# A change to a kernel

A Trainium2 kernel in Tile. Each change is traced through the code before it is run; then its result is given, and at the end why.

## The inputs

From the reference program:

~~~python
D_MODEL = 1024
BATCH = 1
SEQ = 512
DEPTH = 1
N_HEADS = 8
N_KV_HEADS = 2
HEAD_DIM = 64
GQA_GROUP = N_HEADS // N_KV_HEADS
ATTN_DIM = N_HEADS * HEAD_DIM
KV_DIM = N_KV_HEADS * HEAD_DIM
WINDOW = 128
ATTN_BLOCK = 128
ROT_DIM = HEAD_DIM // 4
ROPE_THETA = 500000.0
CONV_DIM = D_MODEL // 2
CONV_WIDTH = 3
SPLIT_SIZES = (ATTN_DIM, KV_DIM, KV_DIM, CONV_DIM, CONV_DIM, CONV_DIM, D_MODEL, D_MODEL)
PROJ_WIDTH = sum(SPLIT_SIZES)
SPLIT_POINTS = tuple(int(v) for v in np.cumsum(SPLIT_SIZES)[:-1])
N_GROUPS = 4
EXPERTS_PER_GROUP = 8
N_EXPERTS = N_GROUPS * EXPERTS_PER_GROUP
TOP_K = 2
D_FF_EXPERT = D_MODEL // 4
MOE_BLOCK = 128
NORM_EPS = 1e-6
MASK_VALUE = -1e30
DEPTH_2 = 2
GRID_W = 64
Q_BLOCK = 128
ROPE_THETA_2 = 10000.0
EPS = 1e-6
A_HEADS = 8
A_KV_HEADS = 2
B_HEADS = 8
B_Q_RANK = 384
B_KV_RANK = 256
B_NOPE = 64
B_ROPE = 32
B_V = 64
C_HEADS = 16
C_WIN_ROWS = 8
C_WIN_COLS = 16
D_FF = 4 * D_MODEL
A_Q = A_HEADS * HEAD_DIM
A_KV = A_KV_HEADS * HEAD_DIM
def setup_inputs(seed=0):
    out = dict(first_inputs(seed))
    for name, value in second_inputs(seed + 1).items():
        if name != "x":
            out[name + "_2"] = value
    return out
def setup_inputs(seed=0):
    import zlib
    import numpy as np
    out = dict(_drawn_inputs(seed))
    spreads = {}
    factors = {'q_norm_g': 7.567,
     'k_norm_g': 8.0,
     'attn_sink': 8.0,
     'b_router_group': 7.907,
     'b_router_expert': 5.142,
     'norm_mix_2': 4.155,
     'ev_a_q_norm_2': 8.0,
     'ev_a_k_norm_2': 8.0,
     'ev_b_q_norm_2': 8.0,
     'ev_b_kv_norm_2': 8.0,
     'od_rpb_2': 7.115}
    for name, (base, spread) in spreads.items():
        noise = np.random.default_rng([zlib.crc32(name.encode()), seed]).standard_normal(out[name].shape)
        drawn = base * np.exp(spread * noise) if base else spread * noise
        out[name] = __import__('jax').numpy.asarray(drawn.astype(out[name].dtype))
    for name, factor in factors.items():
        out[name] = (out[name] * factor).astype(out[name].dtype)
    return out
~~~

## The kernel

This version passes the check below. Parts that the changes do not touch are left out, as marked.

~~~python
from contextlib import ExitStack
import numpy as np
import concourse.bass as bass
import concourse.tile as tile
from concourse import mybir
F32 = mybir.dt.float32
F32R = mybir.dt.float32r
BF = mybir.dt.bfloat16
I32 = mybir.dt.int32
AF = mybir.ActivationFunctionType
OP = mybir.AluOpType
AX = mybir.AxisListType
T = 512
D = 1024
NB = 8
EPS = 1e-6
NEG = -1e30
NRAW = 3
NSPL = 4
SPL = 512
class Core:
    def __init__(self, ctx, tc, aps):
        self.tc, self.nc, self.a = tc, tc.nc, aps
        self.ctx = ctx
        self.const = ctx.enter_context(tc.tile_pool(name="const", bufs=1))
        self.slab = ctx.enter_context(tc.tile_pool(name="slab", bufs=1))
        self.wp = ctx.enter_context(tc.tile_pool(name="wp", bufs=1))
        self.tmp = ctx.enter_context(tc.tile_pool(name="tmp", bufs=1))
        self.ps = ctx.enter_context(tc.tile_pool(name="ps", bufs=1, space=bass.MemoryType.PSUM))
        self.dram = ctx.enter_context(tc.tile_pool(name="dr", bufs=1, space=bass.MemoryType.DRAM))
# ... lines 31 to 37 stand in the diff
        self.side = []
        self.due = []
        self.ratio = 1.0
        self.raw = {}
        self.spl = {}
    def add_job(self, ap, blocks, split=True, ring=0):
        j = len(self.jobs)
        self.jobs.append((ap, ring))
        gs, off = [], 0
        for w, n in blocks:
            if not split:
                gs.append((off, w * n, w))
                off += w * n
                continue
            while n:
                k = min(n, SPL // w)
                gs.append((off, w * k, w))
                off += w * k
                n -= k
        for i, (o, n, w) in enumerate(gs):
            self.groups.append((j, o, n, w, split, i == len(gs) - 1))
    def _dma(self):
        while self.n_dma < len(self.jobs):
            ap, ring = self.jobs[self.n_dma]
# ... lines 62 to 71 stand in the diff
        del self.raw[j]
        self.rings[self.jobs[j][1]][2] -= 1
        self._dma()
    def _split(self, upto):
        nc = self.nc
        while self.n_split < len(self.groups) and self.n_split <= upto:
            j, off, n, w, split, last = self.groups[self.n_split]
            if not split or j not in self.raw:
                break
            r = self.raw[j][:, off:off + n]
            h = self.wp.tile([128, SPL], F32R, name="wh", tag="wh", bufs=NSPL)
            l = self.wp.tile([128, SPL], F32R, name="wl", tag="wl", bufs=NSPL)
            nc.scalar.copy(h[:, :n], r)
# ... lines 85 to 89 left out
    def blk_w(self, ahead=NSPL - 1):
        g = self.cur
        j, off, n, w, split, last = self.groups[g]
# ... lines 93 to 102 left out
    def take_raw(self):
        j = self.groups[self.cur][0]
        self.cur += 1
        self.n_split = self.cur
        self._dma()
        return j, self.raw[j]
    def mark(self, label):
        pass
    def pool(self, es, name, side="left"):
        return es.enter_context(self.tc.tile_pool(name=name, bufs=1, side=side, reuse_waits="tile"))
    def bank(self, tag="acc"):
        bufs = {"acc": 2, "S": 3, "T": 2, "O": 1}[tag]
        return self.ps.tile([128, 512], F32, name="ps" + tag, tag=tag, bufs=bufs)
    def t512(self, dt=F32, tag="t", bufs=7, pool=None):
        return (pool or self.tmp).tile([128, 512], dt, name=tag, tag=tag, bufs=bufs)
    def run(self, main):
        n = 0.0
        for _ in main:
# ... lines 121 to 129 left out
    def later(self, n, f):
        self.due.append([n, f])
# ... lines 132 to 143 left out
    def mm3(self, acc, wh, wl, xh, xl, first, last):
        nc = self.nc
        nc.tensor.matmul(acc, wh, xh, start=first, stop=False)
        nc.tensor.matmul(acc, wh, xl, start=False, stop=False)
        nc.tensor.matmul(acc, wl, xh, start=False, stop=last)
    def block(self, nk, xh, xl, acc, first=True, last=True, x0=0):
        for k in range(nk):
            wh, wl = self.blk_w()
            self.mm3(acc[:wh.shape[1]], wh, wl, xh[:, x0 + k], xl[:, x0 + k],
                     first and k == 0, last and k == nk - 1)
            yield
    def split(self, src, h, l, scale=None):
        nc = self.nc
        if scale is None:
            nc.scalar.copy(h, src)
            nc.vector.tensor_sub(l, src, h)
        else:
            nc.scalar.activation(h, src, AF.Copy, scale=scale)
            nc.vector.scalar_tensor_tensor(l, src, scale, h, op0=OP.mult, op1=OP.subtract)
# ... lines 163 to 168 left out
        for _ in range(3):
# ... lines 170 to 173 left out
    def few(self, shape, dt=F32):
# ... lines 175 to 180 left out
    def norm_tokens(self, s, n=D):
        t = self.bank("T")
        self.token_sums(s, self.ones[:, 0:1], 1, t, 0)
        a = self.few((4,))
        self.nc.vector.tensor_scalar(a, t[:, :4], 1.0 / n, EPS, op0=OP.mult, op1=OP.add)
        r = self.tmp.tile([128, 4], F32, name="rcol", tag="rcol", bufs=3)
        self.nc.vector.tensor_copy(r, self.rsqrt(a, (4,)))
        return r
# ... lines 189 to 192 left out
    def row_tile(self, cols):
        out = self.tmp.tile([128, T], F32, name="rstd", tag="rstd", bufs=1)
        t = self.bank("T")
        self.rows(cols, t)
        self.nc.scalar.copy(out, t)
        return out
    def norm_begin(self, g0):
        H = self.slab.tile([128, NB, T], F32R, name="xh", tag="H")
        L = self.slab.tile([128, NB, T], F32R, name="xl", tag="L")
        s = self.tmp.tile([128, T], F32, name="ss", tag="ss", bufs=1)
        def done(d, xd):
            self.split(xd, H[:, d], L[:, d], self.gains[:, g0 + d:g0 + d + 1])
            self.square(s, xd, d)
        return H, L, s, done
    def square(self, s, x, d):
        if d == 0:
            self.nc.scalar.activation(s, x, AF.Square)
        else:
            q = self.t512()
            self.nc.scalar.activation(q, x, AF.Square)
            self.nc.gpsimd.tensor_add(s, s, q)
GAINS = dict(norm1=0, norm2=8, mix0=16, mix1=24, ffn0=32, ffn1=40, final=48, q=56, k=57, aq=58, ak=59,
             bq=60, bkv=63, convw=65, convb=77, sink=81)
NGAIN = 89
def setup(c):
    nc, a = c.nc, c.a
    c.gains = c.const.tile([128, NGAIN], F32, name="gains")
# ... lines 220 to 222 left out
    c.ident, c.ones, c.blk = cst[:, 0:128], cst[:, 128:256], cst[:, 256:384]
# ... lines 224 to 228 left out
def ffn(c, X, H, L, s, finish):
    nc = c.nc
    c.mark("ffn")
    with c.tc.tile_pool(name="ffn", bufs=1, reuse_waits="tile") as pool:
        us = {}
        st = {}
        def evac(acc, uh, ul):
            r = c.t512()
            r2 = c.t512()
            u = c.t512()
            nc.scalar.activation(r, acc, AF.Relu)
            nc.gpsimd.tensor_mul(r2, r, st["r2"])
# ... lines 241 to 248 left out
            st["r2"] = c.row_tile(st["q"])
# ... lines 250 to 262 left out
        def down(ch):
            uh, ul = us.pop(ch)
            for d in range(NB):
                acc = c.bank()
                yield from c.block(FC, uh, ul, acc)
                nc.vector.tensor_add(X[:, d], acc, X[:, d])
                if ch == 7:
                    finish(d)
# ... lines 271 to 278 left out
def final_norm(c, X, s, out):
    nc = c.nc
    c.mark("final")
    rstd = c.row_tile(c.norm_tokens(s))
    g0 = GAINS["final"]
# ... lines 284 to 296 left out
def lay_ffn(up, down):
    u = blocks(up, 32, 8).transpose(2, 1, 0, 3).reshape(32, 128, 1024)
    dn = blocks(down, 8, 32)
    jobs = []
# ... lines 301 to 311 left out
class Heads:
    def __init__(self, c, n, cos, sin, mask):
        self.c, self.n, self.cos, self.sin, self.mask = c, n, cos, sin, mask
        self.bank = c.bank("O")
    def take(self, acc, g, b, write):
# ... lines 317 to 319 left out
        nc.scalar.activation(z, acc, AF.Copy, scale=g)
# ... lines 321 to 323 left out
        def turn():
            t1 = c.t512()
            t2 = c.t512()
            nc.vector.stream_shuffle(t2, z, self.mask)
            nc.gpsimd.tensor_mul(t1, z, self.cos)
            nc.gpsimd.tensor_mul(t2, t2, self.sin)
            c.later(5, lambda: add(t1, t2))
        def add(t1, t2):
# ... lines 332 to 335 left out
    def scales(self, rcol):
        c, nc = self.c, self.c.nc
        n = 2 * self.n
        r2 = c.few((4,))
# ... lines 340 to 355 left out
def v_tokens(c, acc, V, rcol):
# ... lines 357 to 359 left out
    def turn():
        t = c.bank("T")
        for i in range(4):
            nc.tensor.transpose(t[:, i * 128:i * 128 + 128], vz[:, i * 128:i * 128 + 128], c.ident)
        nc.vector.tensor_mul(V, t.rearrange("p (i f) -> p i f", f=128), rcol[:, :, None].to_broadcast([128, 4, 128]))
# ... lines 365 to 380 left out
def pairs_attn(c, units, scores, scale, pv, sink=None, lag=2, ready=None):
# ... lines 382 to 385 left out
    def s_step(n):
# ... lines 387 to 393 left out
        src, w = scores(u, hh, i, nm, p)
        nc.scalar.activation(p[:, :w], src, AF.Exp, bias=nm, scale=scale(u, hh, i), accum_out=d["sm"][:, i, hh:hh + 1])
        d["p"][hh, i] = p
    def t_step(n):
# ... lines 398 to 406 left out
        src = t[:, :128 * len(kbs)].rearrange("p (a b) -> p a b", b=128)
# ... lines 408 to 413 left out
    def f_step(u):
# ... lines 415 to 417 left out
            e = c.at.tile([128, 4, 2], F32, name="es", tag="es", bufs=2)
# ... lines 419 to 421 left out
        rs = c.at.tile([128, 4, 2], F32, name="rs", tag="rs", bufs=2)
# ... lines 423 to 429 left out
        rb = c.t512()
# ... lines 431 to 450 left out
def w_jobs(c):
# ... lines 452 to 456 left out
    for j in range(4):
        c.add_job(a["w_in_g"][j], [(128, 16)])
    for j in range(2):
        c.add_job(a["w_ap"][j], [(128, 16)])
    for j in range(4):
        c.add_job(a["w_out"][j], [(128, 16)])
WSWAP = list(range(8, 16)) + list(range(8)) + list(range(16, 32))
class WindowPV:
    def __init__(self, c, V, vcol, oh, ol, bufs):
        self.c, self.V, self.vcol, self.oh, self.ol, self.bufs = c, V, vcol, oh, ol, bufs
# ... lines 467 to 469 left out
        return self.c.at.tile([128, 2, 12, 128], F32, name="pt", tag="pt", bufs=self.bufs)
# ... lines 471 to 473 left out
    def run(self, u, pt, o):
        nc = self.c.nc
        for kb in range(4):
            q = self.kbs(kb)
            for hh in range(2):
                v = self.vcol(u, hh)
                nc.tensor.matmul(o[64 * hh:64 * hh + 64, q[0] * 128:q[-1] * 128 + 128],
                                 self.V[:, kb, v:v + 64],
                                 pt[:, hh, 3 * kb + q[0] - kb + 1:3 * kb + q[-1] - kb + 2, :],
                                 start=kb == 0, stop=kb == 3, skip_group_check=True)
            yield
    def out(self, u, o, rb):
        t = self.c.t512()
        self.c.nc.vector.tensor_mul(t, o, rb)
        self.c.split(t, self.oh[:, u], self.ol[:, u])
class FullPV(WindowPV):
    def kbs(self, i):
        return range(4)
    def alloc(self, u):
        return self.c.slab.tile([128, 2, 4, T], F32, name="pt", tag="X")
    def dst(self, pt, hh, i):
        return pt[:, hh, :, i * 128:i * 128 + 128]
    def run(self, u, pt, o):
        for kb in range(4):
            for hh in range(2):
                v = self.vcol(u, hh)
# ... lines 500 to 506 stand in the diff
    H, L, s, done = c.norm_begin(GAINS["norm1"])
    xin = c.slab.tile([128, NB, T], F32, name="xin", tag="X")
    for d in range(NB):
        nc.sync.dma_start(xin[:, d], a["xT"][:, d])
        if d == 3:
            c._dma()
    for d in range(NB):
        done(d, xin[:, d])
    es1, es2, es3 = ExitStack(), ExitStack(), ExitStack()
    pool2 = c.pool(es1, "win2", "right")
    qst = pool2.tile([128, 4, 2, T], F32R, name="qst")
    oh, ol = qst[:, :, 0], qst[:, :, 1]
    chl = pool2.tile([128, 8, T], F32R, name="chl", tag="sga")
    ch, cl = chl[:, :4], chl[:, 4:]
    mg = c.slab.tile([128, NB, T], F32, name="mg", tag="X")
# ... lines 522 to 532 left out
    nc.vector.tensor_scalar(nsink, G[:, GAINS["sink"]:GAINS["sink"] + 8], -1.0, None, op0=OP.mult)
    st = {}
    def scores(u, hh, i, nm, sm):
# ... lines 536 to 539 left out
        p = c.bank("S")
        for part in range(2):
            nc.tensor.matmul(p[:, :w], qst[:, u, hh, i * 128:i * 128 + 128],
                             kst[:, kv, part, lo * 128:hi * 128 + 128], start=part == 0, stop=part == 1)
        m0 = (lo - i + 1) * 128
        nc.vector.tensor_tensor_reduce(out=sm[:, :w], in0=p[:, :w], in1=wm[:, m0:m0 + w], scale=1.0,
                                       scalar=-3e38, op0=OP.add, op1=OP.max, accum_out=nm)
        nc.vector.tensor_scalar(nm, nm, st["nf"][:, i, h:h + 1], nsink[:, h:h + 1], op0=OP.mult, op1=OP.min)
# ... lines 548 to 554 left out
    def evac(acc, out=None):
        z = c.t512(tag="z2", bufs=4, pool=pool2) if out is None else out
        nc.vector.tensor_mul(z, acc, st["rstd"])
# ... lines 558 to 562 left out
        st["rstd"] = c.row_tile(st["rcol"])
# ... lines 564 to 574 left out
    def main():
# ... lines 576 to 588 left out
        for j in range(4):
            zs = []
            for m in range(3):
                acc = c.bank()
                yield from c.block(8, H, L, acc)
                zs.append(evac(acc))
                if m == 1:
                    u = c.t512()
                    cv = c.t512()
                    nc.gpsimd.tensor_mul(u, zs[0], zs[1])
                    cw = lambda t: G[:, GAINS["convw"] + 4 * t + j:GAINS["convw"] + 4 * t + j + 1]
                    nc.scalar.activation(cv, u, AF.Identity, bias=G[:, GAINS["convb"] + j:GAINS["convb"] + j + 1],
                                         scale=cw(1))
                    nc.vector.scalar_tensor_tensor(cv[:, 1:], u[:, :T - 1], cw(0), cv[:, 1:], op0=OP.mult, op1=OP.add)
                    nc.vector.scalar_tensor_tensor(cv[:, :T - 1], u[:, 1:], cw(2), cv[:, :T - 1], op0=OP.mult, op1=OP.add)
            co = c.t512()
            nc.gpsimd.tensor_mul(co, cv, zs[2])
            c.split(co, ch[:, j], cl[:, j])
        for d in range(NB):
            acc = c.bank()
            yield from c.block(8, H, L, acc)
            z = evac(acc)
            nc.scalar.activation(z, z, AF.Tanh, scale=0.5)
            acc = c.bank()
            yield from c.block(4, ch, cl, acc)
            nc.vector.scalar_tensor_tensor(mg[:, d], z, 1.0, acc, op0=OP.add, op1=OP.mult)
        for d in range(NB):
            acc = c.bank()
            yield from c.block(8, H, L, acc)
            if d == 0:
                st["sga"] = pool2.tile([128, 8, T], F32, name="sga", tag="sga")
            evac(acc, st["sga"][:, d])
            nc.scalar.activation(st["sga"][:, d], st["sga"][:, d], AF.Tanh, scale=0.5)
# ... lines 622 to 624 left out
    mh = pool3.tile([128, NB, T], F32R, name="mh")
    ml = pool3.tile([128, NB, T], F32R, name="ml")
    def main2():
        for d in range(NB):
            acc = c.bank()
            yield from c.block(4, oh, ol, acc)
            t = c.t512()
            t2 = c.t512()
            nc.vector.scalar_tensor_tensor(t, sga[:, d], 1.0, acc, op0=OP.add, op1=OP.mult)
            nc.gpsimd.tensor_add(t2.rearrange("p (c r) -> p r c", r=8), t.rearrange("p (r c) -> p r c", r=8),
                                 mg[:, d].rearrange("p (r c) -> p r c", r=8))
# ... lines 636 to 644 stand in the diff
    nc = c.nc
    nn = {}
    c.mark("out")
    def main():
        c.ratio = 0
        xr = {}
        for d in range(NB):
            for e in range(d, min(NB, d + 2)):
                if e not in xr:
                    xr[e] = c.t512(tag="xres", bufs=3, pool=c.xpool)
                    nc.gpsimd.dma_start(xr[e], res(e))
            acc = c.bank()
            yield from c.block(8, mh, ml, acc)
            if d == 0:
                nn["n"] = norm()
            nc.vector.tensor_add(X[:, d], acc, xr[d])
            nn["n"][3](d, X[:, d])
    c.run(main())
    return nn["n"][:3]
def l0_jobs(c):
    a = c.a
    for j in range(5):
        c.add_job(a["ev_a"][j], [(128, 16)])
    c.add_job(a["ev_b"], [(128, 8), (32, 8)])
    c.add_job(a["ev_ukv"], [(128, 8), (512, 2)])
    for j in range(2):
        c.add_job(a["ev_uq"][j], [(96, 12)])
    for j in range(4):
        c.add_job(a["ev_out"][j], [(128, 16)])
ASWAP = list(range(16, 32)) + list(range(16))
BSWAP = list(range(8, 16)) + list(range(8)) + list(range(24, 32)) + list(range(16, 24))
class Cat:
    def __init__(self, *tiles):
        self.blocks = [t[:, i] for t in tiles for i in range(t.shape[1])]
    def __getitem__(self, ix):
        return self.blocks[ix[1]]
def l0(c, nn, res, norm):
    nc, a, G = c.nc, c.a, c.gains
    H, L, s = nn
    c.mark("l0")
    es = ExitStack()
    pool2 = c.pool(es, "ev2")
# ... lines 687 to 690 left out
    c.at, c.pbufs, c.pw = pool, 3, 512
# ... lines 692 to 701 left out
        for part in range(2):
            nc.tensor.matmul(t, qa[:, u, hh, i * 128:i * 128 + 128], kA[:, u // 2, part], start=part == 0, stop=part == 1)
        nc.vector.tensor_reduce(nm, t, axis=AX.X, op=OP.max)
# ... lines 705 to 717 left out
        nc.vector.tensor_reduce(nm, t, axis=AX.X, op=OP.max)
# ... lines 719 to 728 left out
    def latent(n, g0, dst, tag):
        ss = c.tmp.tile([128, T], F32, name="ss", tag="ss", bufs=1)
# ... lines 731 to 735 left out
        def scale():
            t = c.bank("T")
            c.token_sums(ss, c.ones[:, 0:1], 1, t, 0)
            r2 = c.few((4,))
            nc.vector.tensor_mul(r2, st["rcol"], st["rcol"])
# ... lines 741 to 744 left out
            nc.vector.tensor_mul(o, c.rsqrt(v, (4,)), st["rcol"])
# ... lines 746 to 751 left out
        st["rstd"] = c.row_tile(st["rcol"])
# ... lines 753 to 764 left out
    def main():
# ... lines 766 to 782 left out
        acc = c.bank()
        yield from c.block(8, H, L, acc)
        z = c.t512(tag="z", bufs=4, pool=pool)
        nc.vector.tensor_mul(z[64:96], acc[:32], st["rstd"][:32])
# ... lines 787 to 810 left out
        for i in range(4):
            acc = c.bank()
            for k in range(2):
                x = [ckv[:, part, k, i * 128:i * 128 + 128] for part in range(2)]
                wh, wl = w[k]
# ... lines 816 to 840 left out
    X = c.slab.tile([128, NB, T], F32, name="x", tag="X")
    nn = outproj(c, Cat(qa[:, :, 0], ob[:, :, 0]), Cat(qa[:, :, 1], ob[:, :, 1]), X, res, norm)
# ... lines 843 to 877 left out
def l1(c, nn, res, norm):
    nc, a, G = c.nc, c.a, c.gains
    H, L, s = nn
    c.mark("l1")
    es = ExitStack()
    pool2 = c.pool(es, "od2")
    oh = pool2.tile([128, 8, T], F32R, name="oh")
# ... lines 885 to 887 left out
    c.at, c.pbufs, c.pw = pool, 4, 384
# ... lines 889 to 893 left out
    raw = {}
    bms = {}
    def load_bias(g):
        raw[g] = pool.tile([128, 8, 4, 48], F32, name="bias", tag="bias", bufs=2)
        for qr in range(8):
            src = bass.AP(tensor=rp.tensor, offset=rp.offset + (g * 15 + qr) * 256,
# ... lines 900 to 910 left out
    def scores(u, hh, i, nm, sm):
        if i == 0:
            bms[hh] = qk[u][2][hh]
        q, k, _ = qk[u]
# ... lines 915 to 917 left out
        for part in range(2):
# ... lines 919 to 925 left out
    def main():
        load_bias(0)
        for half in range(2):
            accs = [c.bank(t) for t in (("S", "S", "S", "acc"), ("acc", "T", "T", "O"))[half]]
            for k in range(8):
                wh, wl = c.blk_w()
# ... lines 932 to 939 left out
                    st["rstd"] = c.row_tile(st["rcol"])
            for i in range(4):
                nc.scalar.activation(V[:, i, half * 512:half * 512 + 512], accs[i], AF.Copy,
                                     scale=st["rcol"][:, i:i + 1])
# ... lines 944 to 947 left out
        for u in range(8):
# ... lines 949 to 952 left out
            yield from c.block(8, H, L, acc)
            z = c.t512(tag="z", bufs=2, pool=pool)
            nc.vector.scalar_tensor_tensor(z, acc, 0.125, st["rstd"], op0=OP.mult, op1=OP.mult)
# ... lines 956 to 958 left out
            yield from c.block(8, H, L, acc)
            while u >= 1 and c.started < u:
                yield
            z = c.t512(tag="z", bufs=2, pool=pool)
            nc.vector.tensor_mul(z, acc, st["rstd"])
# ... lines 964 to 969 left out
    c.xpool = c.pool(es, "odx")
    X = c.slab.tile([128, NB, T], F32, name="x", tag="X")
    nn = outproj(c, oh, ol, X, res, norm)
    es.close()
    return X, nn
def lay_l1(i):
    o = {}
    w = i["od_w_qkv_2"][0]
    v = w[:, 2048:].reshape(2, 4, 128, 2, 512)
    o["od_v"] = v.transpose(3, 0, 2, 1, 4).reshape(4, 128, 2048)
# ... lines 980 to 982 left out
    r[:, :, :, 16:47] = i["od_rpb_2"][0].reshape(4, 4, 15, 31).transpose(0, 2, 1, 3)[:, ::-1, :, ::-1]
    o["rpb"] = r
    return o
def l1_constants():
    qc = np.repeat(np.arange(16), 8)[:, None]
    out = []
    for i, k0, n in ((1, 0, 48), (0, 0, 32), (3, 32, 32)):
        c = 16 * i + qc
        cs = np.clip(c - 8, 0, 48)
        kc = np.repeat(np.arange(k0, k0 + n), 8)[None]
        out.append(np.where((kc >= cs) & (kc < cs + 16), 0, NEG).astype(np.float32))
    return {"odmask": np.concatenate(out, axis=1)}
# ... lines 995 to 1018 stand in the diff
        nc.gpsimd.tensor_copy(self.tri, self.mc[:, 512:640])
# ... lines 1020 to 1025 stand in the diff
        nc = self.c.nc
        v = self.small(name + "v", 4, n)
        nc.vector.tensor_tensor(v, src, mx[:, :, None].to_broadcast([128, 4, n]), op=OP.is_equal)
        nc.vector.tensor_mul(v, v, desc[:, None, :].to_broadcast([128, 4, n]))
        vm = self.small(name + "m", 4)
        nc.vector.tensor_reduce(vm, v, axis=AX.X, op=OP.max)
# ... lines 1032 to 1045 stand in the diff
        eg = self.small("eg", 4, 4)
        nc.vector.tensor_sub(eg, gl, gm[:, :, None].to_broadcast([128, 4, 4]))
        nc.scalar.activation(eg, eg, AF.Exp)
        og = self.first("og", gl, gm, self.d4, 4)
        sel = self.small("sel", 4, 32)
        ogx = og[:, :, :, None].to_broadcast([128, 4, 4, 8])
        nc.vector.tensor_mul(sel.rearrange("p b (g e) -> p b g e", e=8), el.rearrange("p b (g e) -> p b g e", e=8), ogx)
        ei = self.small("ei", 4, 8)
        nc.vector.tensor_reduce(ei, sel.rearrange("p b (g e) -> p b e g", e=8), axis=AX.X, op=OP.add)
        m1 = self.small("m1", 4)
        m2 = self.small("m2", 4)
        nc.vector.tensor_reduce(m1, ei, axis=AX.X, op=OP.max)
        o1 = self.first("o1", ei, m1, self.d8, 8)
        e2 = self.small("e2", 4, 8)
        nc.vector.scalar_tensor_tensor(e2, o1, -3e38, ei, op0=OP.mult, op1=OP.add)
        nc.vector.tensor_reduce(m2, e2, axis=AX.X, op=OP.max)
        o2 = self.first("o2", e2, m2, self.d8, 8)
        o12 = self.small("o12", 4, 8)
        nc.vector.tensor_add(o12, o1, o2)
        A = self.small("A", 4, 32)
        A4 = A.rearrange("p b (g e) -> p b g e", e=8)
        nc.vector.tensor_mul(A4, ogx, o12[:, :, None, :].to_broadcast([128, 4, 4, 8]))
        Ab = self.small("Ab", 4, 32, dt=BF)
# ... lines 1069 to 1076 left out
        dm = self.small("dm", 4)
        nc.vector.tensor_sub(dm, m2, m1)
        ex = self.small("ex", 4)
        nc.scalar.activation(ex, dm, AF.Exp)
        gs = self.small("gs", 4)
        nc.vector.tensor_reduce(gs, eg, axis=AX.X, op=OP.add)
        den = self.small("den", 4)
        nc.vector.tensor_scalar(den, ex, 1.0, None, op0=OP.add)
        nc.vector.tensor_mul(den, den, gs)
        g1 = self.small("g1", 4)
        g2 = self.small("g2", 4)
        nc.vector.reciprocal(g1, den)
        nc.vector.tensor_mul(g2, g1, ex)
        gv = self.small("gv", 4, 8)
        nc.vector.tensor_mul(gv, o1, g1[:, :, None].to_broadcast([128, 4, 8]))
        nc.vector.tensor_mul(o2, o2, g2[:, :, None].to_broadcast([128, 4, 8]))
        nc.vector.tensor_add(gv, gv, o2)
# ... lines 1094 to 1103 stand in the diff
        nc.vector.tensor_copy(G3[1], Gp)
        nc.vector.tensor_sub(Gp, Gp, G3[1])
        nc.vector.tensor_copy(G3[2], Gp)
        self.pos = self.small("pos", 4, 32)
        nc.vector.scalar_tensor_tensor(self.pos, pt[:, :128].rearrange("p (b e) -> p b e", e=32), 1.0, A,
                                       op0=OP.add, op1=OP.mult)
        nc.vector.tensor_scalar(self.pos, self.pos, -1.0, None, op0=OP.add)
        cm = self.small("cm", 1)
        nc.vector.tensor_reduce(cm, pt[:, 128:160], axis=AX.X, op=OP.max)
        self.most = self.small("most", 1, dt=I32)
        nc.vector.tensor_copy(self.most, cm)
# ... lines 1115 to 1136 stand in the diff
                                            in_offset=bass.IndirectOffsetOnAxis(ap=idg, axis=0))
        return xg
    def turn(self, xg):
        c, nc = self.c, self.c.nc
        xt = self.pool2.tile([128, 8, 128], F32, name="xt", tag="xt", bufs=2)
        for h in range(2):
# ... lines 1143 to 1175 stand in the diff
        c, nc = self.c, self.c.nc
        for half in range(2):
            acc = c.bank("O" if half else "acc")
            for f in range(2):
                for e in range(2):
                    o = f * 1024 + half * 512
                    nc.tensor.matmul(acc[64 * e:64 * e + 64], ht[:, f, 64 * e:64 * e + 64], ws[e][:, o:o + 512],
                                     start=f == 0, stop=f == 1, skip_group_check=True)
            sl = slice(half * 512, half * 512 + 512)
# ... lines 1185 to 1191 stand in the diff
        c, nc = self.c, self.c.nc
        acc = c.bank()
        n = 0
        for Y, C in slots:
            for y in Y:
                nc.tensor.matmul(acc, y[:, d * 128:d * 128 + 128], C, start=n == 0, stop=n == 2 * len(slots) - 1)
                n += 1
        nc.vector.tensor_add(X[:, d], acc, X[:, d])
    def beyond(self, X):
# ... lines 1201 to 1289 stand in the diff
            xt[p + 1] = m.turn(xg.pop(p + 1))
        q = (p // 2 - 1) * 2
        ds = list(range(4)) if p % 2 == 0 else list(range(4, 8))
        if q >= 0:
            comb(q, ds[0])
            comb(q, ds[1])
        ht = m.turn_hid(hd)
# ... lines 1297 to 1305 stand in the diff
        if d == 0:
            c.mark("lastcomb")
        comb(NP - 2, d)
        if d == 0:
            nn = c.norm_begin(next_g)
        nn[3](d, X[:, d])
        nc.gpsimd.dma_start(c.xdr[:, d], X[:, d])
    m.es.close()
    return nn[:3]
# ... lines 1315 to 1321 stand in the diff
    dn = i["w_down_e"][0].reshape(NP, 2, 2, 128, 1024).transpose(0, 1, 3, 2, 4).reshape(NP, 2, 128, 2048)
    o["e_w"] = np.concatenate([gu, dn], axis=1)
    return o
def moe_constants():
    m = np.zeros((128, 664), np.float32)
    p = np.arange(128)
    m[:, :512] = np.arange(512)
# ... lines 1329 to 1335 left out
def feat3(w):
    return np.concatenate([feat(r) for r in w], axis=1)
def perm(x):
    return x.reshape(x.shape[:-1] + (8, 64)).swapaxes(-1, -2).reshape(x.shape)
def mblocks(w, order, per):
    kb = w.shape[0] // 128
    b = w.reshape(kb, 128, -1, 128).transpose(2, 1, 0, 3)[order]
    n = len(order) // per
    return b.reshape(n, per, 128, kb * 128).transpose(0, 2, 1, 3).reshape(n, 128, per * kb * 128)
def lay_window(i):
# ... lines 1346 to 1348 left out
    o["w_gccp"] = np.concatenate([mblocks(w, list(range(26, 34)), 1),
                                  mblocks(i["w_conv_proj"][0], list(range(8)), 1)], axis=2)
# ... lines 1351 to 1353 left out
    xT = i["x"][0].T.reshape(8, 128, 512).transpose(1, 0, 2)
    o["xT"] = xT
    o["xP"] = perm(xT)
# ... lines 1357 to 1364 left out
    return np.concatenate(cols, axis=1)
def rope_consts(theta, dim, pos):
    inv = np.power(np.float64(np.float32(theta)), (-np.arange(0, dim, 2, dtype=np.float32) / np.float32(dim)).astype(np.float64))
    ang = (pos.astype(np.float32)[None, :] * inv.astype(np.float32)[:, None]).astype(np.float64)
    cos, sin = np.cos(ang), np.sin(ang)
    return np.concatenate([cos, cos]).astype(np.float32), np.concatenate([-sin, sin]).astype(np.float32)
def constants():
# ... lines 1372 to 1379 left out
    wc, ws = np.ones((64, T), np.float32), np.zeros((64, T), np.float32)
    wc[:16], ws[:16] = c, s
    o["wcos"], o["wsin"] = np.tile(wc, (2, 1)), np.tile(ws, (2, 1))
# ... lines 1383 to 1388 left out
def layout(i):
    i = {k: np.asarray(v) for k, v in i.items()}
    o = {"gains": lay_gains(i)}
# ... lines 1392 to 1397 left out
def body(ctx, tc, a):
    ctx.enter_context(tc.manual_schedule())
    c = Core(ctx, tc, a)
    nc = c.nc
    w_jobs(c)
    moe_jobs(c)
    l0_jobs(c)
    ffn_jobs(c, "ffn0")
    l1_jobs(c)
    ffn_jobs(c, "ffn1")
# ... lines 1408 to 1414 stand in the diff
    def fin0(d):
        if d == 0:
            box["n"] = c.norm_begin(GAINS["mix1"])
        box["n"][3](d, X[:, d])
        nc.gpsimd.dma_start(c.xdr2[:, d], X[:, d])
    ffn(c, X, *nn, fin0)
    X, nn = l1(c, box["n"][:3], lambda d: c.xdr2[:, d], lambda: c.norm_begin(GAINS["ffn1"]))
    s = c.tmp.tile([128, T], F32, name="ss", tag="ss", bufs=1)
    def fin1(d):
        c.square(s, X[:, d], d)
    ffn(c, X, *nn, fin1)
    final_norm(c, X, s, a["out"])
def kernel(**inputs):
# ... lines 1428 to 1431 left out
    a = {n: nc.dram_tensor(n, v.shape, mybir.dt.from_np(v.dtype), kind="ExternalInput").ap() for n, v in arrays.items()}
    a["out"] = nc.dram_tensor("out", (128, NB, T), F32, kind="ExternalOutput").ap()
# ... lines 1434 to 1436 left out
    o = r.results[0]["out"].transpose(1, 0, 2).reshape(D, 64, 8)
    return np.ascontiguousarray(o.transpose(2, 1, 0).reshape(1, T, D))
~~~

## The check

Each version is built for the chip and then run in the instruction-level simulator with its race detector on. The run must end, and the outputs must be finite and agree with the reference within bounds. A version can fail by a data race, a semaphore race, a deadlock, NaN or inf, wrong values, a read of memory that it has not written, or a refusal by the build. The simulator fills memory that was never written with NaN and refuses most reads of bytes that still belong to an earlier tile. Tile gives a tile its slot at its first write; tiles of one tag take their slots in the order in which the code first writes them, while other ready work may be reordered; a deadlock over slots is found when the kernel is built. The race detector takes semaphore waits and drains, with what follows from them, as order. Queue order serves between TensorE's matmuls and transposes, except in the row-tile case below; on another engine it does not order a compute instruction's write after an earlier compute instruction's read, whatever the distance. It also counts as data races, when nothing orders them, two engines on one PSUM bank and 32-partition quadrant, reads included; two matmuls from different row tiles of one tiling mode into one bank and quadrant; and two Pool instructions in which different Q7 cores both read or both write the same 16 partitions, the cores being counted from each operand's start partition. A wait on an engine's compute instruction covers its earlier compute instructions. Most reads of SBUF or PSUM bytes last written under another tensor's name are refused, padding included.

## Change 1, to the kernel above

~~~diff
--- before.py
+++ after.py
@@ -31,7 +31,8 @@
         self.jobs = []
         self.groups = []
         self.n_dma = 0
-        self.rings = [[self.wp, NRAW, 0], None]
+        raw = lambda: self.wp.tile([128, 2048], F32, name="raw", tag="raw", bufs=NRAW)
+        self.rings = [[raw, NRAW, 0], None, None]
         self.n_split = 0
         self.cur = 0
         self.blk_off = 0
@@ -62,10 +63,11 @@
             r = self.rings[ring]
             if r is None or r[2] == r[1]:
                 break
-            t = r[0].tile([128, 2048], F32, name="raw", tag="raw", bufs=r[1])
+            t = r[0]()
             r[2] += 1
-            n = ap.shape[1]
-            self.nc.sync.dma_start(t[:, :n], ap)
+            n = int(np.prod(ap.shape[1:]))
+            o = t[:, :n]
+            self.nc.sync.dma_start(o if len(ap.shape) == 2 else o.rearrange("p (a b) -> p a b", a=ap.shape[1]), ap)
             self.raw[self.n_dma] = t
             self.n_dma += 1
     def _free(self, j):
@@ -500,7 +502,7 @@
                 self.c.nc.tensor.matmul(o[64 * hh:64 * hh + 64], self.V[:, kb, v:v + 64], pt[:, hh, kb],
                                         start=kb == 0, stop=kb == 3, skip_group_check=True)
             yield
-def window(c, norm):
+def window(c):
     nc, a = c.nc, c.a
     G = c.gains
     c.mark("win")
@@ -636,9 +638,9 @@
             c.split(t2, mh[:, d], ml[:, d], 0.5)
     c.run(main2())
     es1.close()
-    c.moe = Moe(c)
+    m = c.moe = Moe(c)
     X = c.slab.tile([128, NB, T], F32, name="x", tag="X")
-    nn = outproj(c, mh, ml, X, lambda d: a["xP"][:, d], norm)
+    nn = outproj(c, mh, ml, X, lambda d: a["xP"][:, d], m.norm)
     es3.close()
     return X, nn
 def outproj(c, mh, ml, X, res, norm):
@@ -995,24 +997,36 @@
 NE = 32
 NP = 16
 CAP = 64
-NEXP = 5
+NI = 12
 def moe_jobs(c):
-    a = c.a
-    c.add_job(a["w_r"], [(36, 8)])
-    for n in range(6 * NP):
-        c.add_job(a["e_w"][n // 6, n % 6], [(2048, 1)], split=False, ring=int(n % (NRAW + NEXP) >= NRAW))
+    for n in range(3 * NP):
+        w = c.a["e_w"][n // 3]
+        o = 2 * (n % 3)
+        ring = (2, 2, 1, 1, 0)[n % 5]
+        if ring:
+            c.add_job(w[o:o + 2].rearrange("e p n -> p e n"), [(4096, 1)], split=False, ring=ring)
+        else:
+            for e in range(2):
+                c.add_job(w[o + e], [(2048, 1)], split=False, ring=0)
 class Moe:
     def __init__(self, c):
         self.es = ExitStack()
         self.c = c
         self.pool = pool = c.pool(self.es, "moe", "right")
-        c.rings[1] = [pool, NEXP, 0]
+        self.turns = 0
+        c.rings[1] = [lambda: pool.tile([128, 4096], F32, name="ew", tag="ew", bufs=2), 2, 0]
+        c.rings[2] = [self.slab, 2, 0]
         c._dma()
         nc, a = c.nc, c.a
         self.rb = pool.tile([128, 36], F32, name="rb")
         self.mc = pool.tile([128, 664], F32, name="mc")
+        wr = pool.tile([128, 8, 36], F32, name="wr")
+        nc.gpsimd.dma_start(wr, a["w_r"])
         nc.gpsimd.dma_start(self.rb, a["rbias"])
         nc.gpsimd.dma_start(self.mc, a["mcst"])
+        self.wh = pool.tile([128, 8, 36], F32R, name="wrh")
+        self.wl = pool.tile([128, 8, 36], F32R, name="wrl")
+        c.split(wr, self.wh, self.wl)
         self.iota = self.mc[:, 0:512]
         self.tri = pool.tile([128, 128], BF, name="tri")
         self.onesb = pool.tile([128, 128], BF, name="onesb")
@@ -1020,6 +1034,30 @@
         nc.gpsimd.memset(self.onesb, 1.0)
         self.d4, self.d8 = self.mc[:, 640:644], self.mc[:, 644:652]
         self.hrows = c.dram.tile([T, D], F32, name="hrows")
+    def slab(self):
+        tag = "HL"[self.turns % 2]
+        self.turns += 1
+        return self.c.slab.tile([128, 4096], F32, name="es" + tag, tag=tag)
+    def norm(self):
+        c, nc = self.c, self.c.nc
+        s = c.tmp.tile([128, T], F32, name="ss", tag="ss", bufs=1)
+        self.lacc = c.bank("O")
+        g0 = GAINS["norm2"]
+        def done(d, xd):
+            h, l = c.t512(F32R), c.t512(F32R)
+            c.split(xd, h, l, c.gains[:, g0 + d:g0 + d + 1])
+            c.square(s, xd, d)
+            def pe():
+                c.mm3(self.lacc[:36], self.wh[:, d], self.wl[:, d], h, l, d == 0, d == NB - 1)
+                t = c.bank("T")
+                for b in range(4):
+                    nc.tensor.transpose(t[:, b * 128:b * 128 + 128], xd[:, b * 128:b * 128 + 128], c.ident)
+                hr = c.t512()
+                nc.scalar.copy(hr, t)
+                nc.scalar.dma_start(self.hrows.rearrange("(b p) d -> p b d", p=128)[:, :, d * 128:d * 128 + 128],
+                                    hr.rearrange("p (b d) -> p b d", d=128))
+            c.later(4, pe)
+        return None, None, s, done
     def small(self, name, *shape, dt=F32):
         return self.pool.tile([128, *shape], dt, name=name)
     def first(self, name, src, mx, desc, n):
@@ -1032,14 +1070,18 @@
         o = self.small(name + "o", 4, n)
         nc.vector.tensor_tensor(o, v, vm[:, :, None].to_broadcast([128, 4, n]), op=OP.is_equal)
         return o
-    def route(self, lg):
+    def route(self, s):
         c, nc = self.c, self.c.nc
+        rcol = c.norm_tokens(s)
+        lg = c.t512()
+        nc.scalar.copy(lg[:36], self.lacc[:36])
         t = c.bank("T")
         for b in range(4):
             nc.tensor.transpose(t[:, b * 36:b * 36 + 36], lg[:36, b * 128:b * 128 + 128], c.ident[:36, :36])
         LT = self.small("LT", 4, 36)
-        nc.vector.tensor_add(LT, t[:, :144].rearrange("p (b e) -> p b e", e=36),
-                             self.rb[:, None, :].to_broadcast([128, 4, 36]))
+        nc.vector.tensor_mul(LT, t[:, :144].rearrange("p (b e) -> p b e", e=36),
+                             rcol[:, :, None].to_broadcast([128, 4, 36]))
+        nc.vector.tensor_add(LT, LT, self.rb[:, None, :].to_broadcast([128, 4, 36]))
         gl, el = LT[:, :, 0:4], LT[:, :, 4:36]
         gm = self.small("gm", 4)
         nc.vector.tensor_reduce(gm, gl, axis=AX.X, op=OP.max)
@@ -1094,10 +1136,16 @@
         Gf = self.small("Gf", 4, 32)
         nc.vector.tensor_mul(Gf.rearrange("p b (g e) -> p b g e", e=8), ogx,
                              gv[:, :, None, :].to_broadcast([128, 4, 4, 8]))
-        self.G8 = self.small("G8", 4, NP, 8, dt=BF)
-        nc.gpsimd.tensor_copy(self.G8[:, :, :, 0:2],
+        self.info = self.small("info", 4, NP, NI, dt=BF)
+        nc.gpsimd.tensor_copy(self.info[:, :, :, 0:2],
                               self.mc[:, 652:660].rearrange("p (b o t) -> p b o t", o=1, t=2).to_broadcast([128, 4, NP, 2]))
-        G3 = [self.G8[:, :, :, 2 + i:8:3] for i in range(3)]
+        r3 = self.small("r3", 4, 3, dt=BF)
+        for i in range(3):
+            nc.vector.tensor_copy(r3[:, :, i], rcol)
+            if i < 2:
+                nc.vector.tensor_sub(rcol, rcol, r3[:, :, i])
+        nc.gpsimd.tensor_copy(self.info[:, :, :, 8:11], r3[:, :, None, :].to_broadcast([128, 4, NP, 3]))
+        G3 = [self.info[:, :, :, 2 + i:8:3] for i in range(3)]
         Gp = Gf.rearrange("p b (n e) -> p b n e", e=2)
         nc.vector.tensor_copy(G3[0], Gp)
         nc.vector.tensor_sub(Gp, Gp, G3[0])
@@ -1115,22 +1163,24 @@
         self.idc = self.small("idc", NP)
         self.idg = self.small("idg", NP, dt=I32)
         self.gate = self.small("gate", NP)
-    def slots(self, n, pos, G8, idc, idg, gate):
+        self.rs = self.small("rs", NP)
+    def slots(self, n, pos, info, idc, idg, gate, rs):
         c, nc = self.c, self.c.nc
-        oh = self.pool.tile([128, 4, 8, CAP], BF, name="oh", tag="oh", bufs=2)[:, :, :2 * n]
+        oh = self.pool.tile([128, 4, 8, CAP], BF, name="oh", tag="oh", bufs=1)[:, :, :2 * n]
         nc.vector.tensor_tensor(oh, self.iota[:, None, None, :CAP].to_broadcast([128, 4, 2 * n, CAP]),
                                 pos[:, :, :, None].to_broadcast([128, 4, 2 * n, CAP]), op=OP.is_equal)
         t = c.bank("T")
         for pp in range(n):
             for b in range(4):
-                nc.tensor.matmul(t[:, pp * 8:pp * 8 + 8], oh[:, b, 2 * pp:2 * pp + 2, :].rearrange("p e s -> p (e s)"),
-                                 G8[:, b, pp], start=pp == 0 and b == 0, stop=b == 3, skip_group_check=True)
-        si = self.pool.tile([128, 4, 8], F32, name="si", tag="si", bufs=2)[:, :n]
-        nc.vector.tensor_copy(si, t[:, :8 * n].rearrange("p (a b) -> p a b", b=8))
+                nc.tensor.matmul(t[:, pp * NI:pp * NI + NI], oh[:, b, 2 * pp:2 * pp + 2, :].rearrange("p e s -> p (e s)"),
+                                 info[:, b, pp], start=pp == 0 and b == 0, stop=b == 3, skip_group_check=True)
+        si = self.pool.tile([128, 4, NI], F32, name="si", tag="si", bufs=2)[:, :n]
+        nc.vector.tensor_copy(si, t[:, :NI * n].rearrange("p (a b) -> p a b", b=NI))
         nc.vector.scalar_tensor_tensor(idc, si[:, :, 0], -1.0, si[:, :, 1], op0=OP.add, op1=OP.add)
         nc.vector.tensor_scalar(idg, idc, 0.0, None, op0=OP.max)
         nc.vector.tensor_reduce(gate[0:64], si[0:64, :, 2:5], axis=AX.X, op=OP.add)
         nc.vector.tensor_reduce(gate[64:128], si[64:128, :, 5:8], axis=AX.X, op=OP.add)
+        nc.vector.tensor_reduce(rs, si[:, :, 8:11], axis=AX.X, op=OP.add)
     def gather(self, idg):
         xg = self.pool2.tile([128, D], F32, name="xg", tag="xg", bufs=2)
         self.c.nc.gpsimd.indirect_dma_start(out=xg, out_offset=None, in_=self.hrows,
@@ -1143,33 +1193,31 @@
             t = c.bank("T")
             for d in range(4):
                 nc.tensor.transpose(t[:, d * 128:d * 128 + 128], xg[:, (4 * h + d) * 128:(4 * h + d) * 128 + 128], c.ident)
-            src = t.rearrange("p (d s) -> p d s", s=128)
-            if h:
-                nc.vector.tensor_copy(xt[:, 4 * h:4 * h + 4], src)
-            else:
-                nc.scalar.copy(xt[:, 4 * h:4 * h + 4], src)
+            g = c.gains[:, GAINS["norm2"] + 4 * h:GAINS["norm2"] + 4 * h + 4]
+            nc.vector.tensor_mul(xt[:, 4 * h:4 * h + 4], t.rearrange("p (d s) -> p d s", s=128),
+                                 g[:, :, None].to_broadcast([128, 4, 128]))
         return xt
-    def gu(self, xt, w):
+    def gu(self, xt, w, rs):
         c, nc = self.c, self.c.nc
         acc = c.bank("S")
         for h in range(2):
-            ws = [w(h, e) for e in range(2)]
+            ws = w()
             for k in range(4):
                 for e in range(2):
                     nc.tensor.matmul(acc[64 * e:64 * e + 64], xt[:, 4 * h + k, 64 * e:64 * e + 64],
                                      ws[e][:, k * 512:k * 512 + 512], start=h + k == 0, stop=h == 1 and k == 3,
                                      skip_group_check=True)
-        sl = self.pool2.tile([128, 256], F32, name="sl", tag="sl", bufs=2)
-        hd = self.pool2.tile([128, 256], F32, name="hd", tag="hd", bufs=2)
-        nc.scalar.activation(sl, acc[:, :256], AF.Silu)
-        nc.vector.tensor_mul(hd, sl, acc[:, 256:])
+        sl = c.wp.tile([128, 256], F32, name="sl", tag="wl", bufs=NSPL)
+        hd = c.wp.tile([128, 256], F32, name="hd", tag="wl", bufs=NSPL)
+        nc.scalar.activation(sl, acc[:, :256], AF.Silu, scale=rs)
+        nc.vector.scalar_tensor_tensor(hd, acc[:, 256:], rs, sl, op0=OP.mult, op1=OP.mult)
         return hd
     def turn_hid(self, hd):
         c, nc = self.c, self.c.nc
         t = c.bank("T")
         for f in range(2):
             nc.tensor.transpose(t[:, f * 128:f * 128 + 128], hd[:, f * 128:f * 128 + 128], c.ident)
-        ht = self.pool2.tile([128, 2, 128], F32, name="ht", tag="ht", bufs=2)
+        ht = c.wp.tile([128, 2, 128], F32, name="ht", tag="wl", bufs=NSPL)
         nc.scalar.copy(ht, t[:, :256].rearrange("p (f s) -> p f s", s=128))
         return ht
     def down(self, ht, ws, gate, Y):
@@ -1185,7 +1233,7 @@
             nc.scalar.activation(Y[0][:, sl], acc, AF.Copy, scale=gate)
             nc.vector.scalar_tensor_tensor(Y[1][:, sl], acc, gate, Y[0][:, sl], op0=OP.mult, op1=OP.subtract)
     def spread(self, idc):
-        C = self.pool2.tile([128, T], F32R, name="C", tag="C", bufs=4)
+        C = self.c.wp.tile([128, T], F32R, name="C", tag="wh", bufs=NSPL)
         self.c.nc.vector.tensor_scalar(C, self.iota, idc, None, op0=OP.is_equal)
         return C
     def comb(self, X, d, slots):
@@ -1201,89 +1249,81 @@
         c, nc, tc = self.c, self.c.nc, self.c.tc
         most = nc.values_load(self.most[0:1, 0:1], min_val=0, max_val=T, skip_runtime_bounds_check_because="a count of tokens")
         posd = c.dram.tile([NP, 128, 8], F32, name="posd")
-        g8d = c.dram.tile([NP, 128, 32], BF, name="g8d")
+        infod = c.dram.tile([NP, 128, 4 * NI], BF, name="infod")
         with tc.If(most > CAP):
             for b in range(4):
                 nc.sync.dma_start(posd.rearrange("n p (b e) -> b p n e", e=2)[b],
                                   self.pos[:, b].rearrange("p (n e) -> p n e", e=2))
-                nc.sync.dma_start(g8d.rearrange("n p (b e) -> b p n e", e=8)[b], self.G8[:, b])
+                nc.sync.dma_start(infod.rearrange("n p (b e) -> b p n e", e=NI)[b], self.info[:, b])
             with tc.For_i(0, NP, 1) as i:
                 ps = self.pool.tile([128, 8], F32, name="bps")
-                g8 = self.pool.tile([128, 4, 1, 8], BF, name="bg8")
+                info = self.pool.tile([128, 4, 1, NI], BF, name="binfo")
                 one = bass.ds(i, 1)
                 nc.sync.dma_start(ps, posd[one].rearrange("o p n -> p (o n)"))
-                nc.sync.dma_start(g8.rearrange("p b o e -> p (b o e)"), g8d[one].rearrange("o p n -> p (o n)"))
+                nc.sync.dma_start(info.rearrange("p b o e -> p (b o e)"), infod[one].rearrange("o p n -> p (o n)"))
                 for r in range(1, T // CAP):
                     nc.vector.tensor_scalar(ps, ps, -float(CAP), None, op0=OP.add)
                     idc = self.pool.tile([128, 1], F32, name="bidc")
                     idg = self.pool.tile([128, 1], I32, name="bidg")
                     gate = self.pool.tile([128, 1], F32, name="bgate")
-                    self.slots(1, ps.rearrange("p (b e) -> p b e", e=2), g8, idc, idg, gate)
+                    rs = self.pool.tile([128, 1], F32, name="brs")
+                    self.slots(1, ps.rearrange("p (b e) -> p b e", e=2), info, idc, idg, gate, rs)
                     ew = c.a["e_w"]
-                    W = [c.slab.tile([128, 2, 2048], F32, name="bw%d" % e, tag="HL"[e]) for e in range(2)]
-                    for h in range(2):
+                    turned = self.turn(self.gather(idg))
+                    def load(n):
+                        W = self.ytile(n % 2).bitcast(F32).rearrange("p a b -> p (a b)")
                         for e in range(2):
-                            nc.sync.dma_start(W[e][:, h], ew[one, 2 * h + e].rearrange("o p n -> p (o n)"))
-                    hd = self.gu(self.turn(self.gather(idg)), lambda h, e: W[e][:, h])
-                    ht = self.turn_hid(hd)
-                    Wd = c.slab.tile([128, 2, 2048], F32, name="bwd", tag="H")
-                    for e in range(2):
-                        nc.sync.dma_start(Wd[:, e], ew[one, 4 + e].rearrange("o p n -> p (o n)"))
-                    Y = c.slab.tile([128, 2, D], F32R, name="by", tag="L")
-                    self.down(ht, [Wd[:, 0], Wd[:, 1]], gate, [Y[:, 0], Y[:, 1]])
+                            nc.sync.dma_start(W[:, 2048 * e:2048 * e + 2048], ew[one, 2 * n + e].rearrange("o p n -> p (o n)"))
+                        return [W[:, :2048], W[:, 2048:]]
+                    ws = [load(0), load(1)]
+                    ht = self.turn_hid(self.gu(turned, lambda: ws.pop(0), rs))
+                    wd = load(2)
+                    Y = self.ytile(1)
+                    self.down(ht, wd, gate, [Y[:, 0], Y[:, 1]])
                     C = self.spread(idc)
                     for d in range(NB):
                         self.comb(X, d, [([Y[:, 0], Y[:, 1]], C)])
+    def ytile(self, part):
+        return self.pool2.tile([128, 4, D], F32R, name="y", tag="y%d" % part)
 def moe(c, X, nn, next_g):
     nc = c.nc
-    G = c.gains
-    H, L, s = nn
     c.mark("moe")
-    g0 = GAINS["norm2"]
     m = c.moe
-    pool = m.pool2 = c.pool(m.es, "moe2")
-    rstd = c.row_tile(c.norm_tokens(s))
-    lacc = c.bank()
-    for _ in c.block(8, H, L, lacc):
-        pass
-    lg = c.t512()
-    nc.vector.tensor_mul(lg[:36], lacc[:36], rstd[:36])
-    m.route(lg)
-    for d in range(NB):
-        z = c.t512()
-        nc.scalar.activation(z, X[:, d], AF.Copy, scale=G[:, g0 + d:g0 + d + 1])
-        nc.gpsimd.tensor_mul(z, z, rstd)
-        t = c.bank("S")
-        for b in range(4):
-            nc.tensor.transpose(t[:, b * 128:b * 128 + 128], z[:, b * 128:b * 128 + 128], c.ident)
-        hr = c.t512()
-        nc.scalar.copy(hr, t)
-        nc.sync.dma_start(m.hrows.rearrange("(b p) d -> p b d", p=128)[:, :, d * 128:d * 128 + 128],
-                          hr.rearrange("p (b d) -> p b d", d=128))
-    for bi in range(4):
-        sl = slice(4 * bi, 4 * bi + 4)
-        m.slots(4, m.pos[:, :, 8 * bi:8 * bi + 8], m.G8[:, :, sl], m.idc[:, sl], m.idg[:, sl], m.gate[:, sl])
+    m.pool2 = c.pool(m.es, "moe2")
+    m.route(nn[2])
+    def slots(p, n):
+        sl = slice(p, p + n)
+        m.slots(n, m.pos[:, :, 2 * p:2 * p + 2 * n], m.info[:, :, sl], m.idc[:, sl], m.idg[:, sl], m.gate[:, sl], m.rs[:, sl])
+    gather = lambda p: m.gather(m.idg[:, p:p + 1])
+    slots(0, 2)
+    xg = {0: gather(0)}
     m.beyond(X)
-    yh = c.slab.tile([128, 4, D], F32R, name="yh", tag="H")
-    yl = c.slab.tile([128, 4, D], F32R, name="yl", tag="L")
+    yh, yl = m.ytile(0), m.ytile(1)
     C = {}
-    Y = {p: (yh[:, p % 4], yl[:, p % 4]) for p in range(NP - 2)}
+    Y = {p: (yh[:, p % 4], yl[:, p % 4]) for p in range(NP)}
     held = []
-    def w_gu(h, e):
+    def w():
         j, r = c.take_raw()
         held.append(j)
-        return r
+        if c.jobs[j][1]:
+            return [r[:, :2048], r[:, 2048:]]
+        j, r2 = c.take_raw()
+        held.append(j)
+        return [r, r2]
     def release():
         while held:
             c._free(held.pop(0))
     comb = lambda q, d: m.comb(X, d, [(Y[q], C[q]), (Y[q + 1], C[q + 1])])
-    gather = lambda p: m.gather(m.idg[:, p:p + 1])
     c.mark("experts")
-    xg = {0: gather(0), 1: gather(1)}
+    xg[1] = gather(1)
     xt = {0: m.turn(xg.pop(0))}
     for p in range(NP):
-        hd = m.gu(xt.pop(p), w_gu)
+        hd = m.gu(xt.pop(p), w, m.rs[:, p:p + 1])
         release()
+        if p == 0:
+            slots(2, 2)
+        elif p in (1, 2, 3):
+            slots(4 * p, 4)
         if p + 2 < NP:
             xg[p + 2] = gather(p + 2)
         if p + 1 < NP:
@@ -1297,9 +1337,7 @@
         if q >= 0:
             comb(q, ds[2])
             comb(q, ds[3])
-        if p >= NP - 2:
-            Y[p] = [pool.tile([128, D], F32R, name="yt", tag="xg" if p == NP - 2 else "xt", bufs=2) for _ in range(2)]
-        m.down(ht, [w_gu(0, e) for e in range(2)], m.gate[:, p:p + 1], Y[p])
+        m.down(ht, w(), m.gate[:, p:p + 1], Y[p])
         release()
         C[p] = m.spread(m.idc[:, p:p + 1])
     for d in range(NB):
@@ -1315,7 +1353,7 @@
 def lay_moe(i):
     o = {}
     wr = np.concatenate([i["w_router_group"][0], i["w_router_expert"][0]], axis=1)
-    o["w_r"] = wr.reshape(8, 128, 36).transpose(1, 0, 2).reshape(128, 288)
+    o["w_r"] = wr.reshape(8, 128, 36).transpose(1, 0, 2)
     o["rbias"] = np.broadcast_to(np.concatenate([i["b_router_group"][0], i["b_router_expert"][0]]), (128, 36))
     gu = np.concatenate([i["w_gate_e"][0], i["w_up_e"][0]], axis=2)
     gu = gu.reshape(NP, 2, 2, 4, 128, 512).transpose(0, 2, 1, 4, 3, 5).reshape(NP, 4, 128, 2048)
@@ -1408,7 +1446,7 @@
     setup(c)
     c.xdr = c.dram.tile([128, NB, T], F32, name="xdr")
     c.xdr2 = c.dram.tile([128, NB, T], F32, name="xdr2")
-    X, nn = window(c, lambda: c.norm_begin(GAINS["norm2"]))
+    X, nn = window(c)
     nn = moe(c, X, nn, GAINS["mix0"])
     X, nn = l0(c, nn, lambda d: c.xdr[:, d], lambda: c.norm_begin(GAINS["ffn0"]))
     box = {}
~~~

### Trace

1. The hunks, in order.
- Rings: each ring holds an allocator; a third ring is added.
- `_dma`: accepts 3-D sources, `[128, 2, 2048]` into `t[:, :4096]`.
- `window`: `outproj` takes `m.norm`.
- `moe_jobs`: the `w_r` job goes; 48 weight pairs take rings (2, 2, 1, 1, 0).
- `Moe.__init__`: ring 1 is tag `ew`, 2 × 16 KiB; ring 2 is slab tags H, L; `wr`, `wrh`, `wrl` are new.
- `slab`, `norm`: router matmuls into bank O, transposes into bank T, stores to `hrows`, deferred by `c.later(4, pe)`.
- `route`: `rcol` scales the logits after the transpose.
- `info` replaces `G8`, 12 columns, `r3` in 8:11.
- `slots`: `oh` has bufs 1, matmuls read NI = 12 columns, `rs` is new.
- `turn`, `gu`, `turn_hid`, `spread`: gain and `rs` applied late; tiles move to tags `wl`, `wh`.
- `beyond`: `infod`, weights in `ytile`.
- `moe`: `slots` calls staggered, `Y` in tags y0, y1.
- `lay_moe`, `body`: `w_r` is `[128, 8, 36]`; the call changes.

2. Who writes each of the 12 columns of `info`? The tile is `self.small("info", 4, NP, NI, dt=BF)`, shape `[128, 4, 16, 12]`.
- `nc.gpsimd.tensor_copy(self.info[:, :, :, 0:2], ...)` writes columns 0 and 1.
- `G3 = [self.info[:, :, :, 2 + i:8:3] ...]` gives {2, 5}, {3, 6}, {4, 7}, each written by `tensor_copy(G3[i], Gp)`.
- `nc.gpsimd.tensor_copy(self.info[:, :, :, 8:11], r3...)` writes 8, 9, 10.

The old tile had 8 columns, all covered. The new one has 12, with 11 covered. `info` is a new name, and the diff holds no memset of it. Lines 1094 to 1114 are all printed, between the diff and the kernel listing, and hold no other writer. Column 11 is never written.

3. Is column 11 read? In `slots` the moving operand is `info[:, b, pp]`, with no slice on the last dimension, into `t[:, pp * NI:pp * NI + NI]`. The first call is `slots(0, 2)`, with `m.info[:, :, 0:2]`. At pp = 0, b = 0 the matmul reads elements 0 to 11 of each partition, bytes 0 to 23; bytes 22 and 23 are column 11. At pp = 1 it reads bytes 24 to 47, 46 and 47 unwritten. The last call, `slots(12, 4)`, does the same up to pair 15. This read is outside `tc.If`, so it occurs on every schedule.

4. What lies in those bytes? Pool `moe` opens on side "right" directly after `es1.close()`, which releases `win2`, also on the right. `win2` held `qst` (16 KiB), tag `sga` (16 KiB) and `z2` (4 × 2 KiB), 40 KiB, all written. `moe` is larger: `ew` alone is 32 KiB, `oh` 4 KiB, `mc` 2,656 bytes, three router tiles 3,456 bytes, `info` 1,536 bytes. Two cases follow. If `info` sits on bytes last written under another name, the read is refused, padding included. If it sits on bytes never touched, column 11 holds NaN; it feeds only output column 11, which `tensor_copy(si, t[:, :NI * n])` carries into `si`, while the consumers read `si` columns 0, 1, 2:5, 5:8 and 8:11 only. That case is still a read of unwritten memory, with NaN on the way. The address is not printed. By this point the right pool `win2` and the attention pool have covered much of the free region, so bytes of an earlier tile are the likelier content. Either way the read is of bytes that `info` never wrote.

5. Does the build run out of space first? In the MoE phase, `ew` shrinks from 5 × 8 = 40 KiB to 32 KiB, and `oh` from 8 to 4 KiB. `moe2` gains y0 and y1, 32 KiB, and loses `C` (8 KiB) and `sl`, `hd`, `ht` (6 KiB). The router tiles add about 3.4 KiB. The net growth is about 10 KiB. A rough total: slab 48, wp 40, tmp near 19, `moe` near 50, `moe2` 48, const about 2, near 207 KiB against about 208 usable. The tmp and const tiles at lines 163 to 180 and 220 to 228 are left out, so the byte total cannot be formed. A refusal is possible and is not shown.

6. Can rings deadlock? After `Moe.__init__`, once the last `w_out` job is issued, pairs n = 0, 1 take slab H and L, n = 2, 3 take `ew`, and n = 4 waits for ring 0 counts. The norm1 `H` and `L` were last read in the gate loop of `main`, before `main2`, so the slots are free. The sync queue may still hold `w_out` jobs, but `_dma` issues in job order and those come earlier. `m.norm` returns `None, None, s`, so nothing else claims H or L. In `beyond` the weights now use y0 and y1, so the loop does not ask for slots that prefetched weights hold. The last ring 2 jobs are n = 45, 46, read by `gu` at p = 15, before `c.norm_begin(next_g)`. `self.turns` alternates and frees are in order. No cycle here.

7. Tag `t` (bufs 7) with deferred `pe`. Per d: `h`, `l`, `q`, then `hr` four yields later, in the middle of the next block. For d = 1: h1, l1, q1 take three slots, `pe` reads h1 and l1, and hr1 takes a fourth before h2. Reuse of the slots of h1 and l1 comes only after these reads. Whether `run` flushes `due` at its end, for d = 7, is in lines 121 to 143, left out.

8. Bank O and the flags. `lacc[:36]` gets `start` at d = 0 and `stop` at d = 7; the transposes go to bank T, `outproj` uses `acc`. No other group opens on O until `down`. `nc.scalar.copy(lg[:36], self.lacc[:36])` reads only written partitions. In `slots`, four pairs use 48 columns of one bank with `start` only on the first matmul and disjoint columns, the idiom that the Trainium skill's "PSUM — Partial Sum Buffer" lists as working. Sound.

9. Tags `wl` and `wh`, 4 slots. Per p: `sl`, `hd`, `ht`, each read within the trip. `C[0]`, `C[1]` are read at p = 2, 3; `C[4]` is written at the end of p = 4, after those reads. Split weight tiles are not live if `_split` stops at unsplit groups, and `if not split ...: break` does that.

10. Values and staggering. The logit is (W · g·x) · rcol + bias, as before. `xt` is g·x of the gathered rows, `rs` is the sum of three bf16 parts of rcol, and `Silu(rs·a) · (rs·b)` matches. `tensor_sub(rcol, ...)` destroys `rcol` after its use in `LT`. `gather(p + 2)` at p = 0 follows `slots(2, 2)`; at p = 2 it needs pair 4, made at p = 1; pair 15 is made at p = 3. `Y[p]` at p = 4 overwrites slot 0 after the p = 2, 3 combines; pairs 14, 15 use slots 2, 3. These close.

11. Weighing. The one fault certain on every schedule is the matmul in `slots(0, 2)` reading column 11 of `info`, which no line writes. It should be refused as a read of unwritten bytes or of an earlier tile's bytes. A space refusal at build would come earlier but is unproven. The forecast is the unwritten read.

Verdict before the run: it reads memory that it has not written, or goes out of bounds (chance of passing: 22 in 100).

### Result

The version deadlocked.

~~~text
DeadlockException: Deadlock detected!
Tile xg_3103 (needed by I-3059, BassTileConditionalBlock from kernel.py::1253) is waiting for a slot of tag 'xg' (without tag= or offset=, a tile's tag is its name) of pool 'moe2' (bufs=2); only 1 of that tag's slots is held (by xg_3046), but this control-flow block can't start until as many are free as its body uses.
If the tiles on a line above must be live at the same time, raise bufs= for their tag or give some of them another tag.
  line 1472, in kernel: with tile.TileContext(nc) as tc, ExitStack() as ctx:
~~~

## Trying a fix

The message puts `xg_3103` inside the conditional block at line 1253, the `tc.If` of `beyond`; `xg_3046` is outside it and holds one of the two `xg` slots of pool `moe2`. The changed line `xg = {0: gather(0)}` writes that outer tile before `m.beyond(X)`, but its last reader, `m.turn(xg.pop(0))`, comes after the block. The body gathers seven times, for r = 1 to 7, so it uses both slots and cannot start with one free. The block waits for the tile, and the tile's release waits behind the block. The repair tried here keeps `xg` empty across the block. Turning early would only hold an `xt` slot instead, and a third buffer costs 4 KiB, so the gather moves behind `beyond`. The unwritten column of step 2, a separate defect, gets a memset.

~~~diff
--- before.py
+++ after.py
@@ -1138,4 +1138,5 @@
                              gv[:, :, None, :].to_broadcast([128, 4, 4, 8]))
         self.info = self.small("info", 4, NP, NI, dt=BF)
+        nc.gpsimd.memset(self.info[:, :, :, 11:12], 0.0)
         nc.gpsimd.tensor_copy(self.info[:, :, :, 0:2],
                               self.mc[:, 652:660].rearrange("p (b o t) -> p b o t", o=1, t=2).to_broadcast([128, 4, NP, 2]))
@@ -1297,5 +1298,4 @@
     gather = lambda p: m.gather(m.idg[:, p:p + 1])
     slots(0, 2)
-    xg = {0: gather(0)}
     m.beyond(X)
     yh, yl = m.ytile(0), m.ytile(1)
@@ -1316,5 +1316,5 @@
     comb = lambda q, d: m.comb(X, d, [(Y[q], C[q]), (Y[q + 1], C[q + 1])])
     c.mark("experts")
-    xg[1] = gather(1)
+    xg = {0: gather(0), 1: gather(1)}
     xt = {0: m.turn(xg.pop(0))}
     for p in range(NP):
~~~

With both gathers behind `beyond`, no `xg` or `xt` tile lives across the block; `y0` and `y1` are first written after it too. Pairs 0 and 1 have their indices from `slots(0, 2)`. The memset fills column 11 before any matmul or the copy to `infod` reads it, and takes no space. What remains is a fault the deadlock hid: the space total of step 5, another tag held across the block, or a race. A pass is more likely than not. Chance of passing: 77 in 100.

The patched version passed the check.

The run confirms that the deadlock is gone and that no other fault stopped the patched version, which was not run on a chip. Moving the gather cures the fault and gives up its start ahead of `beyond`. The memset closes a real gap in `info`, but no run tested it alone, so its need for the check is not proven. The forecast's "first written after it too" is false: the body of `beyond` writes `y0` and `y1` first, through `ytile`; only `yh` and `yl` come after. Whether a third `xg` buffer would have been enough was not run: the seven gathers of the body share one tag and could take the third slot as well.

## Why change 1 failed

The rule that decides is the message's own: for a tag such as `xg`, whose tiles used in the body are all first written there, a control-flow block starts only when as many slots are free as its body uses, so a tile of that tag live across it takes from that count. In the original kernel `beyond` gathered under the same tag, but the gathers of `moe` stood after it. That order kept both slots free.

On a chip. The build stops while the instructions are being ordered, so no program exists and nothing reaches a chip.

The trace in hindsight. Step 6 closed with "No cycle here" after checking tags H, L, `ew`, y0 and y1. It never set the other tags that the body of `beyond` allocates against the tiles live at `tc.If`, among them `xg`, `xt`, `oh`, `si`, `wl`, `wh` and the PSUM tags. Step 1 summed the hunk up as "`slots` calls staggered, `Y` in tags y0, y1" and missed that `gather(0)` moved above `m.beyond(X)`.

Step 11 therefore ranked a run-time read first. Its "one fault certain on every schedule" is false: the slot deadlock is certain too, and it stops the build before any read can occur. Steps 2 and 3 hold. What step 4 forecast for the read was not run. The space refusal that step 5 left possible did not occur in the patched version.

To carry over. When an allocation moves ahead of a `tc.If` or `tc.For_i` block, or its last reader moves behind one, or the body takes a new tag, list every tag that the body allocates and check whether a tile of that tag is still live at entry with its reader traced after the block. If one is, compare the slots that it leaves free with the number that the body uses; the fault is there only when too few are left. Rank such a build-time slot deadlock ahead of any run-time read fault.
